# A change to a kernel

A Trainium2 kernel in raw Bass. Each change is traced through the code before it is run; then its result is given, and at the end why.

## The inputs

From the reference program:

~~~python
D_MODEL = 1024
BATCH = 1
SEQ = 2048
DEPTH = 1
N_MIXERS = 2
NORM_EPS = 1e-6
GLA_HEADS = 4
GLA_DK = D_MODEL // 2
GLA_DV = D_MODEL
GLA_DK_HEAD = GLA_DK // GLA_HEADS
GLA_DV_HEAD = GLA_DV // GLA_HEADS
GLA_RANK = 16
GLA_TAU = 16.0
GLA_CHUNK = 64
GLA_IN = 2 * GLA_DK + GLA_DV + GLA_RANK + GLA_DV
DSW_HEADS = 16
DSW_HEAD_DIM = D_MODEL // DSW_HEADS
DSW_WIDTH = DSW_HEADS * DSW_HEAD_DIM
DSW_GROUPS = ((128, 1), (512, 4), (2048, 16))
N_GROUPS = len(DSW_GROUPS)
DSW_IN = N_GROUPS * 3 * DSW_WIDTH + DSW_WIDTH
REL_BUCKETS = 32
REL_MAX_DIST = 2048
D_MIX = D_MODEL
M_HEADS = 4
M_DH = 96
M_W = M_HEADS * M_DH
M_CHUNK = 64
M_CONV = 4
A_HEADS = 6
A_KV = 2
A_DH = 64
A_W = A_HEADS * A_DH
A_KVW = A_KV * A_DH
WINDOW = 128
S_HEADS = 4
S_DH = 64
S_W = S_HEADS * S_DH
S_BLOCK = 128
EPS = 1e-6
SPLITS = (M_W, M_W, M_HEADS, M_HEADS, M_W,
          A_W, A_KVW, A_KVW, A_W,
          S_W, S_W, S_W, S_W)
N_IN = int(sum(SPLITS))
_drawn_inputs = setup_inputs
def setup_inputs(seed=0):
    out = dict(first_inputs(seed))
    for name, value in second_inputs(seed + 1).items():
        if name != "x":
            out[name + "_2"] = value
    return out
def setup_inputs(seed=0):
    import zlib
    import numpy as np
    out = dict(_drawn_inputs(seed))
    spreads = {}
    factors = {'g_post_2': 4.102,
     'm_conv_b_2': 6.072,
     'm_b_i_2': 64.0,
     'm_b_f_2': 24.224,
     'm_norm_g_2': 5.266,
     'm_skip_2': 8.0,
     'a_sinks_2': 25.303}
    for name, (base, spread) in spreads.items():
        noise = np.random.default_rng([zlib.crc32(name.encode()), seed]).standard_normal(out[name].shape)
        drawn = base * np.exp(spread * noise) if base else spread * noise
        out[name] = __import__('jax').numpy.asarray(drawn.astype(out[name].dtype))
    for name, factor in factors.items():
        out[name] = (out[name] * factor).astype(out[name].dtype)
    return out
~~~

## The kernel

This version passes the check below. Parts that the changes do not touch are left out, as marked.

~~~python
from contextlib import ExitStack
import concourse.bass as bass
from concourse import mybir
ALU = mybir.AluOpType
ACT = mybir.ActivationFunctionType
AX = mybir.AxisListType
F32 = mybir.dt.float32
BF16 = mybir.dt.bfloat16
U32 = mybir.dt.uint32
P = 128
S = 2048
D = 1024
T = 128
# ... lines 14 to 27 left out
class Link:
    def __init__(self, eng, sem, base):
        self.eng, self.sem, self.base, self.n = eng, sem, base, 0
    def done(self, ins):
        self.n += 1
        ins.then_inc(self.sem, 1)
        self.eng.wait_ge(self.sem, self.base + self.n)
# ... lines 35 to 44 left out
def gla_phase(nc, x, c, ada_w, ada_b, ada_b_cols, norm_g, w_in, w_alpha, b_alpha, norm_h, w_out, final_g, x1,
              w_all, h_hi, h_lo, mod, all_in, w_2, c_2_row, w_mod_t, b_mod_2, g_pre_2, w2_hi, w2_lo):
    with ExitStack() as ctx:
        def sb(name, shape, dt=F32):
            return ctx.enter_context(nc.sbuf_tensor("g_" + name, shape, dt))
# ... lines 50 to 60 left out
        def carve(n):
            at = used[0]
            used[0] += n
            assert used[0] <= NS * GIN
            return arena[:, at:at + n]
        def carve3(a, b):
            return carve(a * b).rearrange("p (a b) -> p a b", a=a)
# ... lines 68 to 81 left out
        ident = sb("ident", [P, P])
# ... lines 83 to 101 left out
        banks = [ctx.enter_context(nc.psum_tensor(f"g_bank{b}", [P, 512], F32)) for b in range(8)]
        G0, G1, TR, A, O0, O1, KV0, KV1 = banks
# ... lines 104 to 121 left out
        def slot(j):
# ... lines 123 to 132 left out
        def _(sp):
            def wait(name, v):
                if not (isinstance(v, int) and v <= 0):
                    sp.wait_ge(s[name], v)
# ... lines 137 to 141 left out
            for n in range(NW):
# ... lines 143 to 152 left out
                if n == KB:
                    sp.dma_start(xs[:, 0, :], x[0, 0:T, :]).then_inc(x_in[0], 16)
                    for dst, src in small:
                        sp.dma_start(dst, src).then_inc(s["consts_in"], 16)
            def load_piece(j):
                if j >= N_SIDE:
                    return
                if splits(j):
                    rows, cs = w2_piece(split_no(j))
                    sp.dma_start(slot(j), w_2[rows, cs]).then_inc(piece_in[j % 2], 16)
# ... lines 163 to 217 left out
        def _(pool):
            pool.memset(ones[:], 1.0).then_inc(s["pool_pre"], 1)
            pool.memset(ident[:], 0.0).then_inc(s["pool_pre"], 1)
            pool.memset(scan_keep[:], 1.0).then_inc(s["pool_pre"], 1)
            pool.memset(causal_f[:], 1.0).then_inc(s["pool_pre"], 1)
            pool.memset(eps_col, EPS).then_inc(s["pool_pre"], 1)
            pool.memset(one_col, 1.0).then_inc(s["pool_pre"], 1)
            pool.memset(floor_col, FLOOR).then_inc(s["pool_pre"], 1)
            pool.wait_ge(s["pool_pre"], 7)
            pool.affine_select(out=ident[:], in_=ident[:], compare_op=ALU.not_equal, fill=1.0, base=0,
                               pattern=[[-1, P]], channel_multiplier=1).then_inc(s["pool_pre"], 1)
            pool.memset(scan_keep[:].rearrange("p (c t) -> p c t", t=CH)[:, :, 0:1], 0.0).then_inc(s["pool_pre"], 1)
            pool.affine_select(out=causal_f[:], in_=causal_f[:], compare_op=ALU.is_ge, fill=0.0, base=0,
                               pattern=[[1, T]], channel_multiplier=-1).then_inc(s["pool_pre"], 1)
            pool.wait_ge(s["pool_pre"], 10)
            for h in range(GH):
                ins = pool.tensor_copy(causal[:, h * T:(h + 1) * T], causal_f[:])
            ins.then_inc(s["consts_ready"], 1)
# ... lines 236 to 251 left out
        def _(act):
            def wait(name, v):
                if not (isinstance(v, int) and v <= 0):
                    act.wait_ge(s[name], v)
            pre = Link(act, s["act_pre"], 0)
            act.preload_act_table_set("natural_log_exp_and_others")
            act.wait_ge(s["consts_ready"], 1)
            act.wait_ge(s["c_in"], 16)
            act.activation(c_t, c_col, ACT.Exp, scale=-1.0).then_inc(s["c_silu"], 1)
            def x_stats(i, par, half, link, squares=r_sb):
# ... lines 262 to 265 left out
                act.activation(rsx, lnx, ACT.Exp, scale=-0.5).then_inc(s["x_stat"], 1)
            def h_high(i):
                act.wait_ge(s["hf_done"], 2 * (i + 1))
                wait("r_done", 2 * i)
                act.activation(h_hi[:].rearrange("p k t -> p (k t)"), xn[:], ACT.Copy).then_inc(s["h_hi_done"], 1)
            def y_tail(i, link):
# ... lines 272 to 275 left out
                act.activation(rsy, lny, ACT.Exp, scale=-0.5).then_inc(s["y_stat"], 1)
            def og_high(i):
                for n, bank in enumerate((TR, G1)):
                    act.wait_ge(s["ogT_done"], 2 * i + n + 1)
                    wait("y_done", 2 * i)
                    act.activation(og_hi[:, n * 512:(n + 1) * 512], bank[:], ACT.Copy).then_inc(s["og_hi_done"], 1)
            ACT_LINKS = 9
            def piece_highs(jobs):
                for j in jobs:
                    if splits(j):
# ... lines 286 to 289 left out
                        act.activation(piece_hi[:, p % 2, :], slot(j), ACT.Copy).then_inc(s["piece_high"], 1)
            def c2_silu():
# ... lines 292 to 295 left out
                act.activation(e2, e2, ACT.Exp, scale=-1.0, bias=floor_col).then_inc(s["c2_link"], 1)
# ... lines 297 to 299 left out
                act.activation(e2, e2, ACT.Exp, scale=-1.0).then_inc(s["c2_link"], 1)
            def tile(i, par, half, first=False, last=False):
# ... lines 302 to 304 left out
                act.activation(glr[:], A[:, 0:T], ACT.Copy).then_inc(s["glr_copied"], 1)
                act.wait_ge(s["q_done"], i + 1)
                wait("scores_in", 4 * i)
                act.activation(qT, G0[:], ACT.Copy).then_inc(s["q_copied"], 1)
# ... lines 309 to 313 left out
                act.activation(kT, G0[:], ACT.Copy).then_inc(s["k_copied"], 1)
# ... lines 315 to 318 left out
                act.activation(e_q, tmp, ACT.Exp, scale=1.0 / TAU).then_inc(s["exp_q_done"], 1)
                act.activation(e_k, tmp, ACT.Exp, scale=-1.0 / TAU).then_inc(s["exp_k_done"], 1)
                act.activation(e_l, e_l, ACT.Exp, scale=1.0 / TAU).then_inc(s["exp_l_done"], 1)
                wait("o_done", i)
                act.activation(e_b, lg, ACT.Exp, scale=1.0 / TAU).then_inc(s["exp_b_done"], 1)
                for n, bank in enumerate((G0, G1)):
                    act.wait_ge(s["v_done"], 2 * i + n + 1)
                    act.activation(v_sb[:, n * 512:(n + 1) * 512], bank[:], ACT.Copy).then_inc(s["v_copied"], 1)
# ... lines 327 to 335 left out
                act.activation(klT, TR[:], ACT.Copy).then_inc(s["klT_copied"], 1)
# ... lines 337 to 354 left out
                act.activation(rso, lno, ACT.Exp, scale=-0.5).then_inc(s["o_stat"], 1)
                act.wait_ge(s["silu_arg"], i + 1)
                act.activation(sg, sg, ACT.Exp).then_inc(s["silu_exp"], 1)
            for kb in range(KB):
                act.wait_ge(slot_in[(KB + kb) % NS], 16 * ((KB + kb) // NS + 1))
                act.activation(wi_hi[:, kb, :], stage[:, (KB + kb) % NS, :], ACT.Copy).then_inc(s["w_hi"], 1)
# ... lines 361 to 375 left out
        def _(dve):
            def wait(name, v):
                if not (isinstance(v, int) and v <= 0):
                    dve.wait_ge(s[name], v)
            pre = Link(dve, s["dve_pre"], 0)
            dve.wait_ge(s["consts_ready"], 1)
# ... lines 382 to 408 left out
            def pieces(jobs):
                for j in jobs:
# ... lines 411 to 414 left out
                    else:
# ... lines 416 to 418 left out
                        at = slot(j)[:, 0:512]
# ... lines 420 to 432 left out
            def h_low(i):
                dve.wait_ge(s["h_hi_done"], i + 1)
                dve.wait_ge(s["hf_done"], 2 * (i + 1))
                dve.tensor_tensor(h_lo[:].rearrange("p k t -> p (k t)"), xn[:],
                                  h_hi[:].rearrange("p k t -> p (k t)"), ALU.subtract).then_inc(s["h_lo_done"], 1)
# ... lines 438 to 456 left out
            DVE_LINKS = 4
# ... lines 458 to 467 left out
            def tile(i, par, first=False, last=False):
# ... lines 469 to 528 left out
                dve.scalar_tensor_tensor(sg, r_sb, 0.0, sg, ALU.min, ALU.subtract).then_inc(s["silu_arg"], 1)
# ... lines 530 to 541 left out
            def low(kb):
                dve.wait_ge(s["w_hi"], kb + 1)
                dve.tensor_tensor(wi_lo[:, kb, :], stage[:, (KB + kb) % NS, :], wi_hi[:, kb, :],
                                  ALU.subtract).then_inc(s["w_lo"], 1)
            def modulation():
                dve.wait_ge(s["consts_in"], 16 * 7)
# ... lines 548 to 574 left out
        def _(pe):
            def wait(name, v):
                if not (isinstance(v, int) and v <= 0):
                    pe.wait_ge(s[name], v)
# ... lines 579 to 592 left out
            pe.wait_ge(s["consts_ready"], 1)
# ... lines 594 to 703 left out
MH, MD = 4, 96
# ... lines 705 to 708 left out
AH, AKV, AD = 6, 2, 64
AG = AH // AKV
AW = AH * AD
WINDOW = 128
SH, SD = 4, 64
SW = SH * SD
FROW = 32
# ... lines 716 to 729 left out
SLOPES = [2.0 ** (-8.0 * (h + 1) / AH) for h in range(AH)]
def mix_phase(nc, x1, w_all, h_hi, h_lo, mod, all_in, g_pre, conv_w, conv_b, wq, wk, b_i, b_f, norm_h, skip, sinks,
              ym_d, ya_d, sq_d, sk_d, sv_d, sz_d, gate_d):
    with ExitStack() as ctx:
        def sb(name, shape, dt=F32):
            return ctx.enter_context(nc.sbuf_tensor("m_" + name, shape, dt))
# ... lines 736 to 739 left out
        def carve(n, dt=F32):
            at = used[0]
            used[0] += n if dt == F32 else n // 2
            assert used[0] <= SIZE, used[0]
            v = arena[:, at:used[0]]
            return v if dt == F32 else v.bitcast(dt)
        def carve3(a, b, dt=F32):
            return carve(a * b, dt).rearrange("p (a b) -> p a b", a=a)
        pT_hl = carve(2 * AH * 2 * T, BF16).rearrange("p (v n t) -> p v n t", v=2, n=2 * AH)
        z_sb, e_sb = [carve(1024) for _ in range(2)], carve(1024)
        u_sb = carve3(MB, T + TAPS - 1)
        cv, ec, cu, skc = (carve3(MB, T) for _ in range(4))
        ct = ec
        va, vw = carve3(MH, MD + 1), carve3(MH, MD + 1)
        qT, kT, k_tok = carve3(MH, T), carve3(MH, T), carve3(MH, MD)
        dx = carve3(MH, T)
        C_st = [carve3(MH, MD + 1) for _ in range(NC)]
# ... lines 757 to 764 stand in the diff
        ya_hl = carve(2 * AG * T, BF16).rearrange("p (s n) -> p s n", s=2)
        sqk, sv = carve(2 * SW), carve(SW)
        sqk_hl = carve(4 * SW, BF16).rearrange("p (s n) -> p s n", s=2)
        rows = carve(10 * T)[0:MH, :].rearrange("p (n t) -> p n t", n=10)
        li, fr, ft, b_r, g_r, m_r, wi_r, ws_r, nm_r, nM_r = (rows[:, n, :] for n in range(10))
        xs = carve3(2, D)
        xn = carve(D)
        bias = carve3(AH, 2 * T)
# ... lines 773 to 782 stand in the diff
        def col(n):
            at[0] += n
            assert at[0] <= 176
            return cols[:, at[0] - n:at[0]]
        gp_col, h_scale = col(8), col(8)
        eps_col, one_col, floor_col, ssx, lnx, rsx = (col(1) for _ in range(6))
        cw_col, cb_col, hn_col, sk_col = col(TAPS * MB), col(MB), col(MB), col(MB)
        bi_col, bf_col, m_0, m_1 = col(1), col(1), col(1), col(1)
        g_col, x_col, carry = col(MH), col(3 * MH), col(MH)
        w_col, s_col, n_col = x_col[:, 0:MH], x_col[:, MH:2 * MH], x_col[:, 2 * MH:3 * MH]
        dn, rd, ssh, lnh, rsh = col(MH), col(MH), col(MH), col(MH), col(MH)
# ... lines 794 to 800 stand in the diff
                 "qk_scores dx_arg dx_exp dx_done kv_done state_done sz_done sz_read inter_done intra_done "
# ... lines 802 to 808 stand in the diff
        SMALL = 8 + 2 * len(PIECES)
        block = ctx.enter_context(nc.Block())
        def by_head(bank):
            return bank[0:MD, :].rearrange("p (h t) -> p h t", h=MH)
        def by_block(bank):
            return bank[:, 0:MB * T].rearrange("p (b t) -> p b t", b=MB)
        def waiter(eng):
            def wait(name, v):
                if not (isinstance(v, int) and v <= 0):
                    eng.wait_ge(s[name], v)
# ... lines 819 to 823 left out
        def _(sp):
# ... lines 825 to 827 left out
            for n, (h, b) in enumerate(PIECES):
                at, end = max(h * MD, b * P), min((h + 1) * MD, (b + 1) * P)
                for dst, src in ((wq_sb, wq), (wk_sb, wk)):
                    small.append((dst[at - b * P:end - b * P, n, :], src[h, at - h * MD:end - h * MD, :]))
            assert len(small) == SMALL
            sp.wait_ge(s["w_zeroed"], 2)
            for dst, src in small:
                sp.dma_start(dst, src).then_inc(s["consts_in"], 16)
# ... lines 836 to 842 left out
            def tile(i, par, half, first, last):
# ... lines 844 to 846 left out
                if first:
                    sp.dma_start(gate_d.rearrange("(b p) -> p b", p=P), mod[:, 16:24], allow_slow_non_contiguous=True)\
                      .then_inc(s["gate_out"], 16)
# ... lines 850 to 852 left out
                for g in range(2):
                    ps = slice(g * SD, (g + 1) * SD)
# ... lines 855 to 874 left out
            sp.wait_ge(s["gate_out"], 16)
        @block.gpsimd
        def _(pool):
            wait = waiter(pool)
            n_pre = [0]
            def pre(ins):
                n_pre[0] += 1
                ins.then_inc(s["pool_pre"], 1)
                pool.wait_ge(s["pool_pre"], n_pre[0])
            for w in (wq_sb, wk_sb):
                pool.memset(w[:], 0.0).then_inc(s["w_zeroed"], 1)
            pre(pool.memset(ones[:], 1.0))
            pre(pool.memset(eps_col, EPS))
            pre(pool.memset(one_col, 1.0))
            pre(pool.memset(floor_col, FLOOR))
            pre(pool.memset(ident[:], 0.0))
# ... lines 891 to 902 stand in the diff
            for v in (u_sb, C_st[0], m_0):
                pool.memset(v, 0.0)
            pool.memset(va[:, :, MD:MD + 1], 1.0).then_inc(s["consts_ready"], 1)
            pool.wait_ge(s["consts_ready"], 1)
            pre(pool.iota(bias[:, 0, :], pattern=[[-1, 2 * T]], base=WINDOW, channel_multiplier=1,
                          allow_small_or_imprecise_dtypes=True))
            for n in reversed(range(AH)):
                pre(pool.tensor_scalar(bias[:, n, :], bias[:, 0, :], -SLOPES[n], None, ALU.mult))
            pre(pool.affine_select(out=bias, in_=bias, compare_op=ALU.is_ge, fill=MASKED, base=WINDOW,
                                   pattern=[[0, AH], [-1, 2 * T]], channel_multiplier=1))
            pool.affine_select(out=bias, in_=bias, compare_op=ALU.is_ge, fill=MASKED, base=-1,
                               pattern=[[0, AH], [1, 2 * T]], channel_multiplier=-1).then_inc(s["bias_ready"], 1)
            pool.wait_ge(s["consts_in"], 16 * SMALL)
# ... lines 916 to 922 left out
            def split_ym(i):
# ... lines 924 to 927 left out
                pool.tensor_tensor(ym_hl[:, 1], ym, ym_hl[:, 0], ALU.subtract).then_inc(s["ym_split"], 1)
            def split_ya(i):
                pool.wait_ge(s["ya_done"], i + 1)
                wait("ya_out", 16 * i)
                pool.tensor_tensor(ya_hl[:, 0], ya, ones[:].broadcast_to([P, AG * T]), ALU.mult).then_inc(s["ya_split"], 1)
                pool.wait_ge(s["ya_split"], 2 * i + 1)
                pool.tensor_tensor(ya_hl[:, 1], ya, ya_hl[:, 0], ALU.subtract).then_inc(s["ya_split"], 1)
            def tile(i, par, half, first, last):
# ... lines 936 to 954 left out
                slot = i % 3
# ... lines 956 to 958 left out
                pool.tensor_tensor(av_hl[:, 1, slot, :], av, av_hl[:, 0, slot, :], ALU.subtract).then_inc(s["av_lo"], 1)
# ... lines 960 to 967 left out
                pool.tensor_tensor(sqk_hl[:, 1], sqk, sqk_hl[:, 0], ALU.subtract).then_inc(s["sqk_split"], 1)
# ... lines 969 to 974 left out
        def _(act):
            wait = waiter(act)
            act.preload_act_table_set("natural_log_exp_and_others")
            def x_stats(i, par, half, link):
# ... lines 979 to 983 left out
                act.activation(rsx, lnx, ACT.Exp, scale=-0.5).then_inc(s["x_stat"], 1)
            def h_high(i):
                act.wait_ge(s["hf_done"], 2 * i)
                wait("sv_done", i)
                act.activation(h_hi[:].rearrange("p k t -> p (k t)"), xn, ACT.Copy).then_inc(s["h_hi_done"], 1)
            def gate_out(name, bank, n, at, i, par):
                act.wait_ge(s[name + "_done"], i + 1)
                act.activation(z_sb[par][0:n, at[0]:at[1]], bank[0:n, 0:at[1] - at[0]], ACT.Copy)
                act.activation(e_sb[0:n, at[0]:at[1]], bank[0:n, 0:at[1] - at[0]], ACT.Relu, bias=floor_col)\
                   .then_inc(s[name + "_read"], 1)
            ACT_LINKS = 11
            def p_high(i):
                for n, bank in enumerate((B3, B4, B5)):
# ... lines 997 to 999 left out
                    act.activation(pT_hl[:, 0, 4 * n:4 * n + 4, :].rearrange("p (h k) t -> p h k t", k=2)[:, :, k0:2],
                                   bank[:].rearrange("p (h k t) -> p h k t", h=2, k=2)[:, :, k0:2], ACT.Copy)\
                       .then_inc(s["p_hi"], 1)
            def tile(i, par, half, first, last):
# ... lines 1004 to 1006 left out
                act.activation(u_sb[:, :, TAPS - 1:], by_block(G0), ACT.Copy).then_inc(s["u_copied"], 1)
                act.wait_ge(s["gates_read"], i + 1)
                link.done(act.activation(ft, fr, ACT.Abs))
                link.done(act.activation(ft, ft, ACT.Exp, scale=-1.0))
                act.activation(ft, ft, ACT.Ln, bias=one_col[0:MH]).then_inc(s["gate_abs"], 1)
                wait("silu_done", i)
                wait("sz_out", 16 * (i - 1) if not first else 0)
# ... lines 1014 to 1021 stand in the diff
                wait("cu_done", i)
                link.done(act.activation(ec, cv, ACT.Relu, bias=floor_col))
                link.done(act.activation(ec, ec, ACT.Exp, scale=-1.0, bias=floor_col))
                link.done(act.activation(ec, ec, ACT.Ln, bias=one_col))
                act.activation(ec, ec, ACT.Exp, scale=-1.0).then_inc(s["conv_exp"], 1)
                act.wait_ge(s["tv_done"], i + 1)
                wait("av_lo", i)
                act.activation(va[:, :, 0:MD], G1[:, 0:MW].rearrange("p (h e) -> p h e", h=MH), ACT.Copy)
                act.activation(av, G1[:, MW:MW + AKV * AD], ACT.Copy).then_inc(s["tv_copied"], 1)
# ... lines 1031 to 1034 left out
                act.activation(g_col, TR[:, 0:MH], ACT.Copy)
                act.activation(x_col, TR[:, MH:4 * MH], ACT.Exp)
                act.activation(carry[0:MD], TR[0:MD, 4 * MH:5 * MH], ACT.Exp).then_inc(s["cols_exp"], 1)
                act.wait_ge(s["dx_arg"], i + 1)
                act.activation(dx, dx, ACT.Exp).then_inc(s["dx_exp"], 1)
                gate_out("az", G0, P, (384, 768), i, par)
                act.wait_ge(s["qk_done"], i + 1)
                act.activation(qT[0:MD], by_head(B3), ACT.Copy, scale=MD ** -0.5)
                act.activation(kT[0:MD], by_head(B4), ACT.Copy).then_inc(s["qk_copied"], 1)
                act.wait_ge(s["sqk_done"], i + 1)
                wait("sqk_split", 2 * i)
                act.activation(sqk[:, 0:SW], G1[:, 0:SW], ACT.Copy, scale=SD ** -0.5).then_inc(s["sqk_copied"], 1)
                act.activation(sqk[:, SW:2 * SW], G1[:, SW:2 * SW], ACT.Copy).then_inc(s["sqk_copied"], 1)
                gate_out("sz", G0, P, (768, 1024), i, par)
                act.wait_ge(s["sz_read"], i + 1)
                link.done(act.activation(e_sb, e_sb, ACT.Exp, scale=-1.0, bias=floor_col))
                link.done(act.activation(e_sb, e_sb, ACT.Ln, bias=one_col))
                act.activation(e_sb, e_sb, ACT.Exp, scale=-1.0).then_inc(s["silu_rec"], 1)
                act.wait_ge(s["sv_done"], i + 1)
                wait("sv_out", 16 * i)
                act.activation(sv, G1[:, 0:SW], ACT.Copy).then_inc(s["sv_copied"], 1)
# ... lines 1056 to 1058 left out
                for h in range(MH):
                    ins = act.activation(dx[:, h, 0:MD], hh[:, h, :], ACT.Square, accum_out=ssh[:, h:h + 1])
                link.done(ins)
                link.done(act.activation(lnh, ssh, ACT.Ln, scale=1.0 / MD, bias=eps_col))
                act.activation(rsh, lnh, ACT.Exp, scale=-0.5).then_inc(s["h_done"], 1)
                act.wait_ge(s["max_done"], i + 1)
                act.activation(es, es, ACT.Exp)
                for n in range(AH):
                    at = sc[:, n, T if first else 0:2 * T]
                    ins = act.activation(at, at, ACT.Exp, bias=ngm[:, n:n + 1], accum_out=sm[:, n:n + 1])
                ins.then_inc(s["p_done"], 1)
            act.wait_ge(s["consts_ready"], 1)
# ... lines 1071 to 1073 left out
        def _(dve):
# ... lines 1075 to 1079 left out
            def h_make(i):
                for n, bank in enumerate((TR, B5)):
                    dve.wait_ge(s["xT_done"], 2 * (i - 1) + n + 1)
                    for m in range(4):
                        kb = 4 * n + m
                        ins = dve.tensor_scalar(xn[:, kb * T:(kb + 1) * T], bank[:, m * T:(m + 1) * T],
                                                h_scale[:, kb:kb + 1], h_shift[:, kb:kb + 1], ALU.mult, ALU.add)
                    ins.then_inc(s["hf_done"], 1)
            def h_low(i):
                dve.wait_ge(s["h_hi_done"], i)
# ... lines 1090 to 1096 stand in the diff
                wait("ym_split", 2 * i)
                for b in range(MB):
                    ins = dve.scalar_tensor_tensor(ym[:, b, :], B7[:, b * T:(b + 1) * T], hn_col[:, b:b + 1],
                                                   skc[:, b, :], ALU.mult, ALU.add)
                ins.then_inc(s["ym_mid"], 1)
                dve.wait_ge(s["ym_mid"], i + 1)
# ... lines 1103 to 1105 left out
            def p_scale(i):
# ... lines 1107 to 1112 left out
                dve.tensor_tensor(sc[:, :, k0:2 * T], sc[:, :, k0:2 * T], rs_a.unsqueeze(2).broadcast_to([P, AH, 2 * T - k0]),
                                  ALU.mult).then_inc(s["p_scaled"], 1)
            def p_low(i):
                for n, bank in enumerate((B3, B4, B5)):
# ... lines 1117 to 1119 left out
                    dve.tensor_tensor(lo, bank[:].rearrange("p (h k t) -> p h k t", h=2, k=2)[:, :, k0:2], hi, ALU.subtract)\
                       .then_inc(s["p_lo"], 1)
            def window_out(i, par):
                dve.wait_ge(s["av_done"], i + 1)
                wait("ya_split", 2 * i)
                dve.tensor_tensor(ya, B6[:, 0:AG * T], z_sb[par][:, 384:768], ALU.mult).then_inc(s["ya_done"], 1)
            def tile(i, par, half, first, last):
                link = Link(dve, s["dve_link"], DVE_LINKS * i)
                dve.wait_ge(s["gates_done"], i + 1)
                dve.tensor_scalar(li, TR[0:MH, 0:T], bi_col[0:MH], None, ALU.add)
                dve.tensor_scalar(fr, TR[FROW:FROW + MH, 0:T], bf_col[0:MH], None, ALU.add).then_inc(s["gates_read"], 1)
# ... lines 1131 to 1134 left out
                wait("neg_max_done", i)
                link.done(dve.scalar_tensor_tensor(fr, fr, 0.0, ft, ALU.min, ALU.subtract))
                link.done(dve.tensor_tensor_scan(b_r, keep[:], fr, 0.0, ALU.mult, ALU.add))
                link.done(dve.tensor_tensor(g_r, li, b_r, ALU.subtract))
                m_old, m_new = (m_0, m_1) if par == 0 else (m_1, m_0)
                link.done(dve.tensor_tensor_scan(m_r, g_r, g_r, m_old[0:MH], ALU.max, ALU.max))
# ... lines 1141 to 1152 stand in the diff
                dve.wait_ge(s["conv_exp"], i + 1)
                wait("skc_done", i)
                wait("qk_done", i)
                dve.tensor_tensor(cu, cv, ec, ALU.mult).then_inc(s["cu_done"], 1)
                dve.wait_ge(s["cols_exp"], i + 1)
                dve.wait_ge(s["neg_max_done"], i + 1)
                wait("h_done", i)
                for h in range(MH):
                    ins = dve.scalar_tensor_tensor(dx[:, h, :], B7[:, h * T:(h + 1) * T], g_col[:, h:h + 1],
# ... lines 1162 to 1167 left out
                dve.tensor_tensor(vw, va, s_col.unsqueeze(2).broadcast_to([P, MH, MD + 1]), ALU.mult)\
# ... lines 1169 to 1172 left out
                dve.tensor_copy(k_tok, B5[:, 0:MW].rearrange("p (h e) -> p h e", h=MH)).then_inc(s["ktok_copied"], 1)
                dve.wait_ge(s["dx_exp"], i + 1)
                dve.wait_ge(s["qk_scores"], i + 1)
                dve.tensor_tensor(dx, B6[:].rearrange("p (h t) -> p h t", h=MH), dx, ALU.mult)\
# ... lines 1177 to 1201 left out
                if first:
                    dve.wait_ge(s["bias_ready"], 1)
# ... lines 1204 to 1217 left out
            dve.wait_ge(s["consts_ready"], 1)
            dve.wait_ge(s["consts_in"], 16 * SMALL)
            dve.scalar_tensor_tensor(h_scale, mod[:, 8:16], 1.0, gp_col, ALU.add, ALU.mult).then_inc(s["scale_ready"], 1)
            dve.wait_ge(s["scale_ready"], 1)
# ... lines 1222 to 1227 left out
        def _(pe):
# ... lines 1229 to 1247 left out
            pe.wait_ge(s["consts_ready"], 1)
# ... lines 1249 to 1260 left out
            def turn_p(i, first):
                pe.wait_ge(s["p_scaled"], i + 1)
                for n, bank in enumerate((B3, B4, B5)):
                    for k in range(4):
                        head, half = 2 * n + k // 2, k % 2
# ... lines 1266 to 1269 left out
            def p_times_v(i, first):
# ... lines 1271 to 1274 left out
                for n, (half, v, p) in enumerate(terms):
                    slot = (i if half else i - 1) % 3
# ... lines 1277 to 1282 left out
            def turn_h(i):
                pe.wait_ge(s["hh_done"], i + 1)
                flat = hh.rearrange("p h e -> p (h e)")
                for b in range(MB):
                    ins = pe.transpose(B7[:, b * T:(b + 1) * T], flat[:, b * P:(b + 1) * P], ident[:])
                ins.then_inc(s["hT_done"], 1)
            def tile(i, par, half, first, last):
# ... lines 1290 to 1292 left out
                cs = slice(C0["i"], C0["i"] + FROW + MH)
                mm3(TR[0:FROW + MH, 0:T], [(w_hi[:, kb, cs], w_lo[:, kb, cs], h_hi[:, kb, :], h_lo[:, kb, :])
                                           for kb in range(KB)], "gates_done")
                wait("hf_done", 2 * i)
                by_feature(G0, [(C0["u"] + b * P, P) for b in range(MB)], "u_done")
# ... lines 1298 to 1304 left out
                by_feature(G0, [(C0["aq"] + n * P, P) for n in range(AG + 1)], "aqk_done")
                if not first:
                    turn_p(i - 1, i == 1)
                    turn_h(i - 1)
                pe.wait_ge(s["mz_read"], i + 1)
                if first:
# ... lines 1311 to 1329 stand in the diff
                if first:
                    pe.wait_ge(s["consts_in"], 16 * SMALL)
                for n, (h, b) in enumerate(PIECES):
                    hs = slice(h * T, (h + 1) * T)
                    first_b, last_b = (h, b - 1) not in PIECES, (h, b + 1) not in PIECES
                    pe.matmul(B3[0:MD, hs], wq_sb[:, n, :], cu[:, b, :], start=first_b, stop=last_b)
                    ins = pe.matmul(B4[0:MD, hs], wk_sb[:, n, :], cu[:, b, :], start=first_b, stop=last_b)
# ... lines 1337 to 1342 left out
                for h in range(MH):
                    ins = pe.transpose(B5[:, h * MD:(h + 1) * MD], kT[0:MD, h, :], ident[0:MD, 0:MD])
                ins.then_inc(s["ktok_turned"], 1)
                wait("ya_done", i)
                for h in range(MH):
                    ins = pe.matmul(B6[:, h * T:(h + 1) * T], kT[0:MD, h, :], qT[0:MD, h, :], start=True, stop=True)
# ... lines 1349 to 1353 left out
                for h in range(MH):
                    ins = pe.matmul(B3[0:MD, h * (MD + 1):(h + 1) * (MD + 1)], k_tok[:, h, :], vw[:, h, :],
# ... lines 1356 to 1362 left out
                by_feature(G0, [(C0["sz"] + n * P, P) for n in range(2)], "sz_done")
                wait("state_done", i)
                for h in range(MH):
                    ins = pe.matmul(B4[:, h * (MD + 1):(h + 1) * (MD + 1)], qT[0:MD, h, :], C_st[par][0:MD, h, :],
# ... lines 1367 to 1369 left out
                by_token(G1, C0["sv"], SW, "sv_done")
                pe.wait_ge(s["dx_done"], i + 1)
                for h in range(MH):
                    ins = pe.matmul(B7[:, h * (MD + 1):(h + 1) * (MD + 1)], dx[:, h, :], va[:, h, :],
                                    start=True, stop=True)
                ins.then_inc(s["intra_done"], 1)
# ... lines 1376 to 1393 stand in the diff
            turn_h(NT - 1)
            p_times_v(NT - 1, False)
NY = (MW + AW + SW) // P
T2 = 2 * T
NP2 = S // T2
UNITS = 4
def stick_phase(nc, x1, g_post, w2_hi, w2_lo, gate_d, ym_d, ya_d, sq_d, sk_d, sv_d, sz_d, out):
    with ExitStack() as ctx:
        def sb(name, shape, dt=F32):
            return ctx.enter_context(nc.sbuf_tensor("s_" + name, shape, dt))
# ... lines 1404 to 1420 left out
        zero, nothing = sb("zero", [P, P], BF16), sb("nothing", [P, 512], BF16)
# ... lines 1422 to 1424 left out
        keep = sb("keep", [P, 2, T2])
# ... lines 1426 to 1429 left out
        banks = [ctx.enter_context(nc.psum_tensor(f"s_bank{b}", [P, 512], F32)) for b in range(8)]
# ... lines 1431 to 1441 left out
            def wait(name, v):
                if v > 0:
                    eng.wait_ge(s[name], v)
# ... lines 1445 to 1463 left out
        def _(sp):
# ... lines 1465 to 1468 left out
            def weights():
# ... lines 1470 to 1473 left out
                for dst, src in ((g_row[:], gate_d), (gp_row[:], g_post[0])):
                    sp.dma_start(dst, src.partition_broadcast(P)).then_inc(s["consts_in"], 16)
# ... lines 1476 to 1521 left out
        def _(pool):
            wait = waiter(pool)
            n_pre = [0]
            def pre(ins):
                n_pre[0] += 1
                ins.then_inc(s["pool_pre"], 1)
                pool.wait_ge(s["pool_pre"], n_pre[0])
# ... lines 1529 to 1538 left out
            for n in range(2):
                pre(pool.memset(keep[:, n], 1.0))
                pre(pool.affine_select(out=keep[:, n], in_=keep[:, n], compare_op=ALU.is_gt, fill=0.0,
                                       base=-T * (1 - n), pattern=[[1, T2]], channel_multiplier=-1))
                pre(pool.tensor_scalar(cap[:, n], keep[:, n], 0.5, -2.0 * MASKED, ALU.subtract, ALU.mult))
            pool.memset(cols[:, 42:43], 0.0).then_inc(s["consts_ready"], 1)
# ... lines 1545 to 1550 left out
        def _(act):
            wait = waiter(act)
            act.preload_act_table_set("natural_log_exp_and_others")
            act.wait_ge(s["consts_ready"], 1)
# ... lines 1555 to 1558 left out
            def exp_ln(g, k, diagonal, pair):
                act.wait_ge(s["abs_done"], g + 1)
                act.activation(ab[k], ab[k], ACT.Exp, scale=-1.0).then_inc(s["act_link"], 1)
# ... lines 1562 to 1566 left out
            def ys_high(n):
                act.wait_ge(s["ys_done"], n + 1)
                act.activation(ys_hi[:].rearrange("p b t -> p (b t)"), ys, ACT.Copy).then_inc(s["ys_hi_done"], 1)
            def y_out(n, k):
                act.wait_ge(s["y_done"], 4 * n + k + 1)
                wait("y_used", 4 * (n - 1) + k + 1)
                act.activation(y_sb[:, k, :], M[:], ACT.Copy).then_inc(s["y_read"], 1)
# ... lines 1574 to 1580 left out
                else:
# ... lines 1582 to 1585 left out
                    act.activation(rsy[:, tt:tt + 1], lny[:, tt:tt + 1], ACT.Exp, scale=-0.5).then_inc(s["y_stat"], 1)
# ... lines 1587 to 1601 left out
        def _(dve):
            wait = waiter(dve)
            dve.wait_ge(s["consts_ready"], 1)
            def rows():
                dve.wait_ge(s["consts_in"], 32)
# ... lines 1607 to 1630 left out
            def low(g, k, diagonal, pair):
                dve.wait_ge(s["hi_done"], g + 1)
                dve.tensor_tensor(lo[k][:], sp_[k], hi[k][:], ALU.subtract).then_inc(s["lo_done"], 1)
            def exponent(g, k, diagonal, pair):
                dve.wait_ge(s["cs_done"], g + 1)
                wait("av_done", g - 3)
                dve.tensor_tensor(ar[k][:], zs[k][:], C[k % 2][:], ALU.subtract).then_inc(s["arg_done"], 1)
            def gate(n):
# ... lines 1639 to 1646 left out
                dve.tensor_tensor(ys_lo[:].rearrange("p b t -> p (b t)"), ys, ys_hi[:].rearrange("p b t -> p (b t)"),
                                  ALU.subtract).then_inc(s["ys_lo_done"], 1)
# ... lines 1649 to 1678 left out
        def _(pe):
            wait = waiter(pe)
            pe.wait_ge(s["consts_ready"], 1)
# ... lines 1682 to 1786 left out
def _w_in_2_columns():
# ... lines 1788 to 1790 left out
    at, lies = 0, {}
# ... lines 1792 to 1827 left out
~~~

## The check

Each version is built for the chip and then run in the instruction-level simulator with its race detector on. The run must end, and the outputs must be finite and agree with the reference within bounds. A version can fail by a data race, a semaphore race, a deadlock, NaN or inf, wrong values, a read of memory that it has not written, or a refusal by the build. The simulator fills memory that was never written with NaN and refuses most reads of bytes that still belong to an earlier tile.

## Change 1, to the kernel above

~~~diff
--- before.py
+++ after.py
@@ -757,8 +757,10 @@
         nb, hh = carve3(MH, MD + 1), carve3(MH, MD)
         ym = carve3(MB, T)
         ym_hl = carve(2 * MB * T, BF16).rearrange("p (s b t) -> p s b t", s=2, b=MB)
-        aq = carve3(AG, T)
-        ak, av = carve3(2, T), carve(AKV * AD)
+        q_st = carve(AKV * AG * T, BF16).rearrange("p (g n) -> p g n", g=AKV)
+        k_st = carve(2 * AKV * T, BF16).rearrange("p (s g t) -> p s g t", s=2, g=AKV)
+        k_lo = carve(2 * AKV * T, BF16).rearrange("p (s g t) -> p s g t", s=2, g=AKV)
+        av = carve(AKV * AD)
         av_hl = carve(2 * 3 * AKV * AD, BF16).rearrange("p (v s n) -> p v s n", v=2, s=3)
         sc = carve3(AH, 2 * T)
         ya = carve(AG * T)
@@ -773,10 +775,7 @@
         maskneg = sb("maskneg", [P, T])
         ident, ones = sb("ident", [P, P]), sb("ones", [P, 1])
         keep = sb("keep", [MH, T])
-        sel = sb("sel", [3 * FROW, MH, P], BF16)
-        sel_f = sb("sel_f", [FROW, MH, P])
-        nm3 = sb("nm3", [3 * FROW, T], BF16)
-        diag = sb("diag", [MH, MH])
+        sel = sb("sel", [MH, MH, P])
         wq_sb, wk_sb = sb("wq", [P, len(PIECES), MD]), sb("wk", [P, len(PIECES), MD])
         cols = sb("cols", [P, 176])
         at = [0]
@@ -794,7 +793,7 @@
         snk, mx, ngm, es, sm, rs_a = (col(AH) for _ in range(6))
         banks = [ctx.enter_context(nc.psum_tensor(f"m_bank{b}", [P, 512], F32)) for b in range(8)]
         G0, G1, TR, B3, B4, B5, B6, B7 = banks
-        names = ("w_zeroed max_rows_done consts_in pool_pre consts_ready bias_ready scale_ready gate_out "
+        names = ("w_zeroed aqk_high consts_in pool_pre consts_ready bias_ready scale_ready gate_out "
                  "x_stat xn_done xT_done hf_done h_hi_done h_lo_done "
                  "gates_done gates_read gate_abs u_done u_copied mz_done mz_read aqk_done aqk_copied tv_done tv_copied "
                  "cols_done neg_max_done cols_exp az_done az_read qk_done qk_copied ktok_turned ktok_copied sqk_done sqk_copied "
@@ -802,7 +801,7 @@
                  "sv_done sv_copied conv_done conv_link conv_exp cu_done skc_done vw_done num_done h_sq h_done hT_done ym_mid ym_done ym_split "
                  "scores_done hh_done max_done p_done p_scaled pT_done p_hi p_lo av_hi av_lo av_done ya_done ya_split "
                  "rows_done silu_rec silu_done p_link sqk_split ym_out ya_out sq_out sk_out sv_out sz_out dve_pre act_pre dve_link act_link "
-                 "head_2_scored").split()
+                 ).split()
         sem = phase_semaphores(nc, ctx, "m_")
         s = {n: sem(n) for n in names}
         x_in = [sem(f"x_in{n}") for n in range(2)]
@@ -891,12 +890,9 @@
             pre(pool.affine_select(out=ident[:], in_=ident[:], compare_op=ALU.not_equal, fill=1.0, base=0,
                                    pattern=[[-1, P]], channel_multiplier=1))
             pre(pool.memset(keep[:], 1.0))
-            pool.memset(nm3[:], 0.0)
-            pre(pool.memset(sel_f[:], 0.0))
-            pre(pool.affine_select(out=sel_f[:], in_=sel_f[:], compare_op=ALU.not_equal, fill=1.0, base=0,
+            pre(pool.memset(sel[:], 0.0))
+            pre(pool.affine_select(out=sel[:], in_=sel[:], compare_op=ALU.not_equal, fill=1.0, base=0,
                                    pattern=[[-1, MH], [0, P]], channel_multiplier=1))
-            for n in range(3):
-                pre(pool.tensor_copy(sel[n * FROW:(n + 1) * FROW], sel_f[:]))
             pre(pool.memset(maskneg[:], 0.0))
             pre(pool.affine_select(out=maskneg[:], in_=maskneg[:], compare_op=ALU.is_ge, fill=MASKED, base=0,
                                    pattern=[[1, T]], channel_multiplier=-1))
@@ -1014,8 +1010,12 @@
                 gate_out("mz", G1, P, (0, 384), i, par)
                 act.wait_ge(s["aqk_done"], i + 1)
                 wait("scores_done", i)
-                act.activation(aq.rearrange("p j t -> p (j t)"), G0[:, 0:AG * T], ACT.Copy, scale=AD ** -0.5)
-                act.activation(ak[:, par, :], G0[:, AG * T:AG * T + T], ACT.Copy).then_inc(s["aqk_copied"], 1)
+                for g in range(AKV):
+                    ps = slice(g * AD, (g + 1) * AD)
+                    act.activation(q_st[ps, g, :], G0[ps, 0:AG * T], ACT.Copy, scale=AD ** -0.5)
+                    for to in range(AKV):
+                        ins = act.activation(k_st[to * AD:(to + 1) * AD, par, g, :], G0[ps, AG * T:AG * T + T], ACT.Copy)
+                ins.then_inc(s["aqk_high"], 1)
                 if not first:
                     p_high(i - 1)
                 act.wait_ge(s["conv_done"], i + 1)
@@ -1090,7 +1090,7 @@
                 dve.wait_ge(s["hf_done"], 2 * i)
                 dve.tensor_tensor(h_lo[:].rearrange("p k t -> p (k t)"), xn, h_hi[:].rearrange("p k t -> p (k t)"),
                                   ALU.subtract).then_inc(s["h_lo_done"], 1)
-            DVE_LINKS = 19
+            DVE_LINKS = 16
             def heads_out(i, par):
                 dve.wait_ge(s["hT_done"], i + 1)
                 dve.wait_ge(s["skc_done"], i + 1)
@@ -1141,12 +1141,15 @@
                 link.done(dve.tensor_scalar(wi_r, m_r, -1.0, m_old[0:MH], ALU.mult, ALU.add))
                 link.done(dve.tensor_scalar(ws_r, g_r, m_r[:, T - 1:T], None, ALU.subtract))
                 link.done(dve.tensor_tensor(m_new[0:MH], b_r[:, T - 1:T], m_r[:, T - 1:T], ALU.add))
-                link.done(dve.tensor_scalar(diag[:], ident[0:MH, 0:MH], wi_r[:, T - 1:T], None, ALU.mult))
-                dve.scalar_tensor_tensor(nm_r, b_r, -1.0, m_r, ALU.mult, ALU.subtract).then_inc(s["rows_done"], 1)
-                link.done(dve.tensor_scalar(nm3[0:MH], m_r, -1.0, None, ALU.mult))
-                link.done(dve.scalar_tensor_tensor(nM_r, m_r, -1.0, nm3[0:MH], ALU.mult, ALU.subtract))
-                link.done(dve.tensor_copy(nm3[FROW:FROW + MH], nM_r))
-                dve.tensor_tensor(nm3[2 * FROW:2 * FROW + MH], nM_r, nm3[FROW:FROW + MH], ALU.subtract).then_inc(s["max_rows_done"], 1)
+                link.done(dve.scalar_tensor_tensor(nm_r, b_r, -1.0, m_r, ALU.mult, ALU.subtract))
+                dve.tensor_scalar(nM_r, m_r, -1.0, None, ALU.mult).then_inc(s["rows_done"], 1)
+                dve.wait_ge(s["aqk_high"], i + 1)
+                for g in range(AKV):
+                    ps, other = slice(g * AD, (g + 1) * AD), slice((1 - g) * AD, (2 - g) * AD)
+                    dve.scalar_tensor_tensor(q_st[other, g, :], G0[ps, 0:AG * T], AD ** -0.5, q_st[ps, g, :], ALU.mult, ALU.subtract)
+                    for to in (ps, other):
+                        ins = dve.tensor_tensor(k_lo[to, par, g, :], G0[ps, AG * T:AG * T + T], k_st[ps, par, g, :], ALU.subtract)
+                ins.then_inc(s["aqk_copied"], 1)
                 if not first:
                     heads_out(i - 1, 1 - par)
                     p_low(i - 1)
@@ -1311,19 +1314,20 @@
                     arrived(3)
                 by_token(G1, C0["mv"], MW + AKV * AD, "tv_done")
                 pe.wait_ge(s["rows_done"], i + 1)
-                pe.matmul(TR[0:MD, 4 * MH:5 * MH], keep[:, 0:MD], diag[:], start=True, stop=True)
+                for h in range(MH):
+                    pe.matmul(TR[0:MD, 4 * MH + h:4 * MH + h + 1], sel[:, h, 0:MD], wi_r[:, T - 1:T],
+                              start=True, stop=True)
                 for n, row in enumerate((g_r, wi_r, ws_r, nm_r)):
                     ins = pe.transpose(TR[:, n * MH:(n + 1) * MH], row, ident[0:MH, 0:MH])
                 ins.then_inc(s["cols_done"], 1)
+                wait("ym_mid", i)
+                for h in range(MH):
+                    ins = pe.matmul(B7[:, h * T:(h + 1) * T], sel[:, h, :], nM_r, start=True, stop=True)
+                ins.then_inc(s["neg_max_done"], 1)
                 pe.wait_ge(s["aqk_copied"], i + 1)
                 if first:
                     arrived(4)
                 by_feature(G0, [(C0["az"] + n * P, P) for n in range(AG)], "az_done")
-                wait("ym_mid", i)
-                pe.wait_ge(s["max_rows_done"], i + 1)
-                for h in range(MH):
-                    ins = pe.matmul(B7[:, h * T:(h + 1) * T], sel[:, h, :], nm3[:], start=True, stop=True)
-                ins.then_inc(s["neg_max_done"], 1)
                 if not first:
                     p_times_v(i - 1, i == 1)
                 pe.wait_ge(s["cu_done"], i + 1)
@@ -1376,18 +1380,15 @@
                 pe.wait_ge(s["state_done"], i + 1)
                 if not last:
                     pe.wait_ge(s["hf_done"], 2 * (i + 1))
-                for head in (0, 1, 2, 4, 5, 3):
-                    if head == 3:
-                        pe.wait_ge(s["head_2_scored"], i + 1)
+                for head in range(AH):
+                    g, j = head // AG, head % AG
+                    ps, js = slice(g * AD, (g + 1) * AD), slice(j * T, (j + 1) * T)
                     for half in range(1 if first else 0, 2):
                         slot = par if half else 1 - par
-                        g, j = head // AG, head % AG
-                        ps = slice(g * AD, (g + 1) * AD)
                         at = (head % 2) * 2 * T + half * T
-                        ins = pe.matmul((B3, B5, B6)[head // 2][:, at:at + T], aq[ps, j, :], ak[ps, slot, :],
-                                        start=True, stop=True)
-                    if head == 2:
-                        ins.then_inc(s["head_2_scored"], 1)
+                        bank = (B3, B5, B6)[head // 2][:, at:at + T]
+                        pe.matmul(bank, q_st[:, g, js], k_st[:, slot, g, :], start=True, stop=False)
+                        ins = pe.matmul(bank, q_st[:, g, js], k_lo[:, slot, g, :], start=False, stop=True)
                 ins.then_inc(s["scores_done"], 1)
             all_tiles(tile)
             turn_p(NT - 1, False)
~~~

### Trace

1. The hunks in order.
- Carves: fp32 `aq`, `ak` become bf16 `q_st` [128, 2, 384], `k_st` and `k_lo` [128, 2, 2, 128].
- `sel` becomes fp32 [4, 4, 128]; `sel_f`, `nm3`, `diag` go.
- Semaphores: `aqk_high` added; `max_rows_done`, `head_2_scored` removed.
- Pool: builds `sel` directly, on 4 partitions.
- ACT: six copies from G0 into `q_st`, `k_st`; increments `aqk_high`.
- `DVE_LINKS` 19 to 16.
- DVE: `nm_r` linked, `nM_r` carries `rows_done`; low parts into `q_st[other]`, `k_lo`; increments `aqk_copied`.
- PE: four carry matmuls into TR; the B7 `neg_max` matmuls move ahead of the `aqk_copied` wait.
- PE scores: two accumulating bf16 matmuls per (head, half) in B3, B5, B6.

2. Space. Old words: 384 + 256 = 640. New: 384 + 256 + 256 = 896, so 1 KiB more per partition. `SIZE` is left out, so the assert cannot be evaluated. Outside the arena `sel` stays at 2048 bytes, and `sel_f` (2048 bytes), `nm3`, `diag` are freed.

3. `DVE_LINKS`. Removed `link.done`: `diag`, `nm3[0:MH]`, `nM_r`, the `tensor_copy`, four in all. Added: `nm_r`, one. 19 − 4 + 1 = 16, which matches. ACT gains no link, so 11 stands.

4. Contents. For g = 0 ACT writes q high on partitions 0–63 of `q_st[:, 0]` and DVE writes q low on 64–127. For g = 1 high sits on 64–127 and low on 0–63. `k_st[:, par, g]` holds k high of group g on both halves, `k_lo` the low part on both. The first matmul gives (q_hi + q_lo)·k_hi, the second adds (q_hi + q_lo)·k_lo. The scale 0.125 is a power of two, applied alike in both parts. All 128 partitions of each operand are written; on tile 0 only `half` 1, slot `par` = 0, is read, and tile 1 reads slot 0 from tile 0. The product is complete.

5. Operand legality. Each DVE low op has one PSUM input (G0) and one SBUF input starting on the same partition, 0 or 64. The Trainium skill, "VectorE: DVE Perf Modes", ties the quadrant hang and the refusal to two SBUF inputs starting apart; that case does not arise here. Outputs start 64 partitions from the inputs in some ops. The old code had DVE shifts of 32 and 64 on 4 partitions; whether a 64-partition shift on ACT is accepted, the Trainium skill does not say. This stays an open build risk.

6. `sel` and the carry. `channel_multiplier=1` with `[-1, MH]` fills 1.0 where p = h, so `sel[:, h, :]` selects row h. `pre` orders memset and select, and `consts_ready` comes later on Pool. Carry column 16 + h receives `wi_r[h, 127]` on 96 partitions, as `keep`·`diag` did. Each matmul is `start=True, stop=True`, so cleared bits lose no sum. `wi_r` is linked before `rows_done`. These matmuls write a single fp32 column with fp32 operands; legality of that width is not settled by the printed lines.

7. `rows_done`. `nm_r` is complete through its link before `nM_r` issues, and `nM_r` carries the increment, so PE's wait for i + 1 covers all five rows. Overwrite of `nM_r` on tile i + 1 follows `wait("neg_max_done", i)`, which for tile 1 is value 1, set by tile 0's B7 matmuls. The move keeps `wait("ym_mid", i)` directly in front. `heads_out(i - 1)` now stands behind the `aqk_high` wait on DVE.

8. Deadlock from that new wait? ACT's `aqk_high` needs `aqk_done` i + 1 and `scores_done` i. PE gives `aqk_done` before `turn_p(i - 1)` and before `rows_done`, `ym_mid` and `aqk_copied` waits. Before it ACT needs `gates_read`, `silu_done` i and `mz_done`. `gates_read` comes at the top of DVE's tile. The place of the `silu_done` increment is left out; PE's existing chain `mz_read` → `rows_done` → `cols_done` does not locate it. `turn_p(i - 1)` needs `p_scaled`, whose call site is also left out; DVE's wait does not depend on `turn_p`, so ACT can release DVE without it. No cycle appears in the printed lines.

9. `q_st`, `k_st`, `k_lo` ordering. ACT writes after `scores_done` i, so tile i − 1's PE reads of `q_st` and slot `par` have ended. DVE writes after `aqk_high` i + 1, which inherits that order. ACT's overwrite of `q_st[ps]` on tile i + 1 against DVE's read on tile i: DVE `aqk_copied` → PE wait → `scores_done` i + 1 → ACT. `aqk_high` rides on the last of six copies and `aqk_copied` on the last of six DVE ops; the Trainium skill, "PSUM — Partial Sum Buffer", gives these queues as strict FIFO, and the same last-instruction form carried the old `aqk_copied`. Among the six DVE ops, g = 0 writes `q_st[64:128, 0]` and reads `q_st[0:64, 0]`; g = 1 touches index 1; `k_lo` is only written. No op reads a neighbour's output.

10. G0 bank. DVE now reads G0 after ACT's copies finish, via `aqk_high`. ACT's next G0 access is `gate_out("az", ...)`, behind `az_done`, behind `aqk_copied`. PE's next G0 write is `az`, after `pe.wait_ge(s["aqk_copied"], i + 1)`, now set by DVE. Between `aqk_done` and that wait PE writes B3–B5, B7, G1, TR only. The bank has one engine at a time.

11. Removal of `head_2_scored`. It separated head 2 (rows 0–63) and head 3 (rows 64–127) writing bank B5 from different row tiles. The Trainium skill, "TensorE: Matmul & The Clock Gate", states that matmuls start and end in program order. All operands now span 128 partitions, one row tile, so the reason for the wait is gone. Each pair opens and closes before the next `start=True` in that bank: B3 columns 0–127, 128–255, 256–383, 384–511 in turn. A later start clears bits of finished groups only, and data stays.

12. B7 move. Formerly `aqk_copied` and `az` stood before the B7 write. Earlier B7 users: `turn_h(i - 1)` on PE, DVE's read closed by `ym_mid` i, and tile i − 1's intra result, read before `hh_done`, which `turn_h` waits on. On the last tile nothing new follows. `ym_mid` i comes from `heads_out(i - 1)`, which needs `hT_done` i, issued earlier on PE.

13. Weighing. Link count, coverage of the split operands, G0 hand-over and slot reuse all close on printed lines. Precision rises or holds: four hi/lo terms for scores, fp32 for the maximum. What remains open is a build refusal (arena size, partition-shifted ACT copies, one-column fp32 matmul) and a cycle through left-out lines. The riskiest new access is DVE's read of G0, closed in front by `dve.wait_ge(s["aqk_high"], i + 1)` and behind by PE's `aqk_copied` wait. The forecast is a pass.

Verdict before the run: it passes the check (chance of passing: 70 in 100).

### Result

The version passed the check. It also gave the right result on a Trainium2 chip.

## Why change 1 passed

A near version failed with a data race:

~~~text
PsumBankConflict: PSUM bank conflict (core 0): PE WRITE(m_bank5) and the earlier PE WRITE(m_bank5) both use PSUM bank 5, partitions 0-31, and nothing orders them: the earlier instruction is PE instruction #7072 and engine PE is only synchronized with PE instructions through #6986. PSUM collision: two Tensor Engine matmuls from different row tiles (stationary operands at SBUF partitions 0 and 64, tiling mode 64x128) write the same PSUM bank quadrant (partitions 0-127 and 0-127) without ordering. The PE array runs different row tiles of one tiling mode concurrently; on trn2 this is NRT error 1004 (PSUM_COLLISION) at 4 or more fp32 columns per matmul and silently wrong sums at 1-2 columns.
[cut]
~~~

From that version to this one:

~~~diff
--- before.py
+++ after.py
@@ -760,5 +760,5 @@
         q_st = carve(AKV * AG * T, BF16).rearrange("p (g n) -> p g n", g=AKV)
         k_st = carve(2 * AKV * T, BF16).rearrange("p (s g t) -> p s g t", s=2, g=AKV)
-        k_lo = carve(2 * T, BF16).rearrange("p (s t) -> p s t", s=2)
+        k_lo = carve(2 * AKV * T, BF16).rearrange("p (s g t) -> p s g t", s=2, g=AKV)
         av = carve(AKV * AD)
         av_hl = carve(2 * 3 * AKV * AD, BF16).rearrange("p (v s n) -> p v s n", v=2, s=3)
@@ -1148,5 +1148,6 @@
                     ps, other = slice(g * AD, (g + 1) * AD), slice((1 - g) * AD, (2 - g) * AD)
                     dve.scalar_tensor_tensor(q_st[other, g, :], G0[ps, 0:AG * T], AD ** -0.5, q_st[ps, g, :], ALU.mult, ALU.subtract)
-                    ins = dve.tensor_tensor(k_lo[ps, par, :], G0[ps, AG * T:AG * T + T], k_st[ps, par, g, :], ALU.subtract)
+                    for to in (ps, other):
+                        ins = dve.tensor_tensor(k_lo[to, par, g, :], G0[ps, AG * T:AG * T + T], k_st[ps, par, g, :], ALU.subtract)
                 ins.then_inc(s["aqk_copied"], 1)
                 if not first:
@@ -1388,5 +1389,5 @@
                         bank = (B3, B5, B6)[head // 2][:, at:at + T]
                         pe.matmul(bank, q_st[:, g, js], k_st[:, slot, g, :], start=True, stop=False)
-                        ins = pe.matmul(bank, q_st[ps, g, js], k_lo[ps, slot, :], start=False, stop=True)
+                        ins = pe.matmul(bank, q_st[:, g, js], k_lo[:, slot, g, :], start=False, stop=True)
                 ins.then_inc(s["scores_done"], 1)
             all_tiles(tile)
~~~

The riskiest place is the removal of `head_2_scored`. Heads 2 and 3 share `B5` (`head // 2` = 1) but belong to groups 0 and 1, whose data start at SBUF partitions 0 and 64.

The rule comes from the message and from the Trainium skill, "PSUM — Partial Sum Buffer": matmuls of different row tiles of one tiling mode run concurrently and may not write one bank quadrant without ordering. Program order, stated in "TensorE: Matmul & The Clock Gate", does not exclude that overlap. The old code guarded the pair with `if head == 3: pe.wait_ge(s["head_2_scored"], i + 1)`.

The near version had no such wait and kept a 64-row matmul, `pe.matmul(bank, q_st[ps, g, js], k_lo[ps, slot, :], start=False, stop=True)`. Head 2 then ran from partition 0 and head 3 from partition 64, both into `m_bank5`, matching "stationary operands at SBUF partitions 0 and 64, tiling mode 64x128". The message names no heads, but only `B5` mixes the two groups, so #7072, which the message calls the earlier instruction, is likely head 2's, since `for head in range(AH)` issues head 2 first.

This version uses `q_st[:, g, js]` and `k_lo[:, slot, g, :]`, 128 partitions each, so every score matmul lies in one row tile. `for to in (ps, other)` writes both halves of `k_lo[:, par, g]`, so that wider read finds written data.

The trace in hindsight. The forecast was right. Step 11 decided it: all score operands span 128 partitions, one row tile, so `head_2_scored` is not needed; step 4 showed both halves written. Step 2 is false in one number: `sel` does not stay at 2048 bytes but grows from 1024 bytes per partition (512 BF16 elements) to 2048 (512 fp32), while the freed `sel_f` alone gives back 2048. Step 13's "Precision rises or holds" does not hold for the score operands: fp32 `aq` and `ak` became pairs of bf16, which keep fewer bits, and the pass shows only that the outputs stayed within the bounds.

Step 2 rested on the left-out `SIZE`. Step 8 rested on the left-out places of `silu_done` and `p_scaled`. Steps 5 and 6 left legality open. The pass settles the arena size, the absence of a cycle and the build's acceptance of both forms; the chip run shows that the 64-partition shifted copies and the one-column fp32 matmuls gave the right result there. Step 13 ranked the G0 read as riskiest; the near version's run points to `B5`.

To carry over. When a change removes a wait between matmuls that write one PSUM bank, check the partition range of the operands of every matmul into that bank, the accumulating second one included. The wait can go where they all lie in one row tile; where different row tiles of one tiling mode write the same bank quadrant, something else has to order them.
